# Rework of the kernel's tail: last output pair on TensorE, final gating and residual add on VectorE and GpSimd, final stores, and one reordered weight split in the last attention head

A Trainium2 kernel in raw Bass, reviewed for correctness before it was run.

## The reference

~~~python
import math
import jax, jax.numpy as jnp
from jax import lax
import numpy as np
D_MODEL = 2048
BATCH = 1
SEQ = 256
DEPTH = 2
GRID_W = 64
CTX_LEN = 256
N_MIXERS = 2
EPS = 1e-6
GLA_HEADS = 4
GLA_KEY_DIM = D_MODEL // 2
GLA_VAL_DIM = D_MODEL
GLA_DK = GLA_KEY_DIM // GLA_HEADS
GLA_DV = GLA_VAL_DIM // GLA_HEADS
GLA_GATE_RANK = 16
GLA_GATE_NORM = 16.0
GLA_CHUNK = 64
GLA_IN_DIM = 2 * GLA_KEY_DIM + 2 * GLA_VAL_DIM
DIFF_HEAD_DIM = 128
DIFF_HEADS = D_MODEL // (2 * DIFF_HEAD_DIM)
DIFF_VAL_DIM = 2 * DIFF_HEAD_DIM
DIFF_WIDTH = DIFF_HEADS * DIFF_VAL_DIM
DIFF_IN_DIM = 4 * DIFF_WIDTH
Q_BLOCK = 128
ROPE_BASE = 10000.0
kernel_name = "hybrid_gla_diffattn_prefix_dit"
def rmsnorm(x, w):
    xf = x.astype(jnp.float32)
    y = xf * lax.rsqrt(jnp.mean(xf * xf, axis=-1, keepdims=True) + EPS)
    return (y * w.astype(jnp.float32)).astype(x.dtype)
def adaln(cond, w, b):
    m = jax.nn.silu(cond) @ w + b
    return jnp.split(m, 3, axis=-1)
def axial_rope_tables(n_tokens):
    rows_n = n_tokens // GRID_W
    row = jnp.repeat(jnp.arange(rows_n), GRID_W).astype(jnp.float32)
    col = jnp.tile(jnp.arange(GRID_W), rows_n).astype(jnp.float32)
    half = DIFF_HEAD_DIM // 2
    inv_freq = ROPE_BASE ** (-jnp.arange(0, half, 2, dtype=jnp.float32) / half)
    ang_r = row[:, None] * inv_freq
    ang_c = col[:, None] * inv_freq
    ang = jnp.concatenate([ang_r, ang_r, ang_c, ang_c], axis=-1)
    return jnp.cos(ang), jnp.sin(ang)
def apply_axial_rope(t, cos, sin):
    q4 = DIFF_HEAD_DIM // 4
    x1, x2, x3, x4 = t[..., :q4], t[..., q4:2 * q4], t[..., 2 * q4:3 * q4], t[..., 3 * q4:]
    rot = jnp.concatenate([-x2, x1, -x4, x3], axis=-1)
    cb = cos[None, :, None, None, :]
    sb = sin[None, :, None, None, :]
    return (t * cb + rot * sb).astype(t.dtype)
def gla_scan(q, k, v, log_a, s0):
    b_, t_, h_, _ = q.shape
    dv = v.shape[-1]
    n = t_ // GLA_CHUNK
    def chunks(t):
        return t.astype(jnp.float32).reshape(b_, n, GLA_CHUNK, h_, t.shape[-1]).transpose(1, 0, 3, 2, 4)
    lower = jnp.tril(jnp.ones((GLA_CHUNK, GLA_CHUNK), dtype=bool))
    def step(S, inp):
        qc, kc, vc, ac = inp
        bcum = jnp.cumsum(ac, axis=-2)
        o_inter = jnp.einsum('bhid,bhde->bhie', qc * jnp.exp(bcum), S)
        rel = bcum[:, :, :, None, :] - bcum[:, :, None, :, :]
        decay = jnp.exp(jnp.where(lower[:, :, None], rel, -jnp.inf))
        scores = jnp.einsum('bhid,bhjd,bhijd->bhij', qc, kc, decay)
        o_intra = jnp.einsum('bhij,bhje->bhie', scores, vc)
        b_last = bcum[:, :, -1:, :]
        S_new = jnp.exp(b_last[:, :, 0, :])[..., None] * S + jnp.einsum(
            'bhjd,bhje->bhde', kc * jnp.exp(b_last - bcum), vc)
        return S_new, o_inter + o_intra
    s_fin, o = lax.scan(step, s0, (chunks(q), chunks(k), chunks(v), chunks(log_a)))
    o = o.transpose(1, 0, 3, 2, 4).reshape(b_, t_, h_, dv)
    return o, s_fin
def gla_bidir(q, k, v, la_f, la_b, s0_f, s0_b):
    o_f, s_f = gla_scan(q, k, v, la_f, s0_f)
    fl = lambda t: jnp.flip(t, axis=1)
    o_b, s_b = gla_scan(fl(q), fl(k), fl(v), fl(la_b), s0_b)
    return o_f + fl(o_b), s_f, s_b
def gla_mixer(h, hc, w_in, gate_a1, gate_a2, gate_b, gn_w, w_out, need_ctx):
    def project(t):
        bt, tt = t.shape[:2]
        p = t @ w_in
        q, k, v, g = jnp.split(p, [GLA_KEY_DIM, 2 * GLA_KEY_DIM, 2 * GLA_KEY_DIM + GLA_VAL_DIM], axis=-1)
        q = q.reshape(bt, tt, GLA_HEADS, GLA_DK) * (GLA_DK ** -0.5)
        k = k.reshape(bt, tt, GLA_HEADS, GLA_DK)
        v = v.reshape(bt, tt, GLA_HEADS, GLA_DV)
        tf = t.astype(jnp.float32)
        las = [(jax.nn.log_sigmoid((tf @ gate_a1[d]) @ gate_a2[d] + gate_b[d]) / GLA_GATE_NORM
                ).reshape(bt, tt, GLA_HEADS, GLA_DK) for d in range(2)]
        return q, k, v, g, las[0], las[1]
    def finish(o, g):
        bt, tt = o.shape[:2]
        o = rmsnorm(o, gn_w).reshape(bt, tt, GLA_VAL_DIM).astype(g.dtype)
        return (o * jax.nn.silu(g)) @ w_out
    b_ = h.shape[0]
    zeros = jnp.zeros((b_, GLA_HEADS, GLA_DK, GLA_DV), jnp.float32)
    qc, kc, vc, gc, lafc, labc = project(hc)
    o_c, s_f, s_b = gla_bidir(qc, kc, vc, lafc, labc, zeros, zeros)
    q, k, v, g, laf, lab = project(h)
    o, _, _ = gla_bidir(q, k, v, laf, lab, s_f, s_b)
    y = finish(o, g)
    yc = finish(o_c, gc) if need_ctx else None
    return y, yc
def diff_attend(qb, k_all, v_all, lam):
    s = jnp.einsum('bqhmd,bkhmd->bhmqk', qb, k_all) * (DIFF_HEAD_DIM ** -0.5)
    p = jax.nn.softmax(s, axis=-1)
    a = p[:, :, 0] - lam * p[:, :, 1]
    return jnp.einsum('bhqk,bkhe->bqhe', a, v_all)
def diff_mixer(h, hc, w_in, qn_w, kn_w, lam_v, subln_w, w_out, lambda_init, cos, sin, need_ctx):
    def project(t):
        bt, tt = t.shape[:2]
        q, k, v, g = jnp.split(t @ w_in, 4, axis=-1)
        q = rmsnorm(q.reshape(bt, tt, DIFF_HEADS, 2, DIFF_HEAD_DIM), qn_w)
        k = rmsnorm(k.reshape(bt, tt, DIFF_HEADS, 2, DIFF_HEAD_DIM), kn_w)
        v = v.reshape(bt, tt, DIFF_HEADS, DIFF_VAL_DIM)
        return q, k, v, g
    lv = lam_v.astype(jnp.float32)
    lam = jnp.exp(jnp.sum(lv[0] * lv[1])) - jnp.exp(jnp.sum(lv[2] * lv[3])) + lambda_init
    q, k, v, g = project(h)
    q = apply_axial_rope(q, cos, sin)
    k = apply_axial_rope(k, cos, sin)
    qc, kc, vc, gc = project(hc)
    f32 = jnp.float32
    k_all = jnp.concatenate([k, kc], axis=1).astype(f32)
    v_all = jnp.concatenate([v, vc], axis=1).astype(f32)
    b_, s_ = h.shape[:2]
    nblk = s_ // Q_BLOCK
    q_blocks = q.astype(f32).reshape(b_, nblk, Q_BLOCK, DIFF_HEADS, 2, DIFF_HEAD_DIM).transpose(1, 0, 2, 3, 4, 5)
    o = lax.map(lambda qb: diff_attend(qb, k_all, v_all, lam), q_blocks)
    o = o.transpose(1, 0, 2, 3, 4).reshape(b_, s_, DIFF_HEADS, DIFF_VAL_DIM)
    def finish(o, g):
        bt, tt = o.shape[:2]
        o = (rmsnorm(o, subln_w) * (1.0 - lambda_init)).reshape(bt, tt, DIFF_WIDTH).astype(g.dtype)
        return (o * jax.nn.silu(g)) @ w_out
    y = finish(o, g)
    yc = None
    if need_ctx:
        o_c = diff_attend(qc.astype(f32), kc.astype(f32), vc.astype(f32), lam)
        yc = finish(o_c, gc)
    return y, yc
def setup_inputs(seed: int = 0) -> dict:
    key = jax.random.key(seed)
    ks = jax.random.split(key, 24)
    n_a = (DEPTH + N_MIXERS - 1) // N_MIXERS
    n_b = DEPTH // N_MIXERS
    nrm = jax.random.normal
    f32 = jnp.float32
    D = D_MODEL
    return {
        "x": nrm(ks[0], (BATCH, SEQ, D), f32),
        "c": nrm(ks[1], (BATCH, D), f32),
        "ctx": nrm(ks[2], (BATCH, CTX_LEN, D), f32),
        "c_ctx": nrm(ks[3], (D,), f32),
        "norm_w": 1.0 + 0.02 * nrm(ks[4], (DEPTH, D), f32),
        "ada_w": nrm(ks[5], (DEPTH, D, 3 * D), f32) * D ** -0.5,
        "ada_b": 0.02 * nrm(ks[6], (DEPTH, 3 * D), f32),
        "gla_w_in": nrm(ks[7], (n_a, D, GLA_IN_DIM), f32) * D ** -0.5,
        "gla_gate_a1": nrm(ks[8], (n_a, 2, D, GLA_GATE_RANK), f32) * D ** -0.5,
        "gla_gate_a2": nrm(ks[9], (n_a, 2, GLA_GATE_RANK, GLA_KEY_DIM), f32) * GLA_GATE_RANK ** -0.5,
        "gla_gate_b": 0.1 * nrm(ks[10], (n_a, 2, GLA_KEY_DIM), f32),
        "gla_gn_w": 1.0 + 0.02 * nrm(ks[11], (n_a, GLA_DV), f32),
        "gla_w_out": nrm(ks[12], (n_a, GLA_VAL_DIM, D), f32) * GLA_VAL_DIM ** -0.5,
        "diff_w_in": nrm(ks[13], (n_b, D, DIFF_IN_DIM), f32) * D ** -0.5,
        "diff_qn_w": 1.0 + 0.02 * nrm(ks[14], (n_b, 2, DIFF_HEAD_DIM), f32),
        "diff_kn_w": 1.0 + 0.02 * nrm(ks[15], (n_b, 2, DIFF_HEAD_DIM), f32),
        "diff_lam": 0.1 * nrm(ks[16], (n_b, 4, DIFF_HEAD_DIM), f32),
        "diff_subln_w": 1.0 + 0.02 * nrm(ks[17], (n_b, DIFF_VAL_DIM), f32),
        "diff_w_out": nrm(ks[18], (n_b, DIFF_WIDTH, D), f32) * DIFF_WIDTH ** -0.5,
    }
def reference(x, c, ctx, c_ctx, norm_w, ada_w, ada_b,
              gla_w_in, gla_gate_a1, gla_gate_a2, gla_gate_b, gla_gn_w, gla_w_out,
              diff_w_in, diff_qn_w, diff_kn_w, diff_lam, diff_subln_w, diff_w_out):
    cos, sin = axial_rope_tables(x.shape[1])
    for i in range(DEPTH):
        last = i == DEPTH - 1
        j = i // N_MIXERS
        shift, scale, gate = adaln(c, ada_w[i], ada_b[i])
        shift_c, scale_c, gate_c = adaln(c_ctx, ada_w[i], ada_b[i])
        h = rmsnorm(x, norm_w[i]) * (1.0 + scale[:, None]) + shift[:, None]
        hc = rmsnorm(ctx, norm_w[i]) * (1.0 + scale_c) + shift_c
        if i % N_MIXERS == 0:
            y, yc = gla_mixer(h, hc, gla_w_in[j], gla_gate_a1[j], gla_gate_a2[j], gla_gate_b[j],
                              gla_gn_w[j], gla_w_out[j], not last)
        else:
            lambda_init = 0.8 - 0.6 * math.exp(-0.3 * i)
            y, yc = diff_mixer(h, hc, diff_w_in[j], diff_qn_w[j], diff_kn_w[j], diff_lam[j],
                               diff_subln_w[j], diff_w_out[j], lambda_init, cos, sin, not last)
        x = x + gate[:, None] * y
        if not last:
            ctx = ctx + gate_c * yc
    return x
_drawn_inputs = setup_inputs
def setup_inputs(seed=0):
    import zlib
    import numpy as np
    out = dict(_drawn_inputs(seed))
    spreads = {}
    factors = {'norm_w': 3.164,
     'gla_gn_w': 5.721,
     'diff_qn_w': 8.0,
     'diff_kn_w': 8.0,
     'diff_subln_w': 8.0}
    for name, (base, spread) in spreads.items():
        noise = np.random.default_rng([zlib.crc32(name.encode()), seed]).standard_normal(out[name].shape)
        drawn = base * np.exp(spread * noise) if base else spread * noise
        out[name] = __import__('jax').numpy.asarray(drawn.astype(out[name].dtype))
    for name, factor in factors.items():
        out[name] = (out[name] * factor).astype(out[name].dtype)
    return out
~~~

## The kernel before

This version passed the check below.

Parts that the change does not touch are left out, as marked.

~~~python
import math
from contextlib import ExitStack
import numpy as np
import concourse.bass as bass
from concourse import mybir
F32 = mybir.dt.float32
F32R = mybir.dt.float32r
I32 = mybir.dt.int32
ACT = mybir.ActivationFunctionType
ALU = mybir.AluOpType
AX = mybir.AxisListType
P = 128
D = 2048
NT = 4
TOK = NT * P
X0, X1, C0, C1 = range(NT)
NK = D // P
CW = 512
PAIRS = NK // 2
RING = 4
EPS = 1e-6
GRID_W = 64
ROPE_BASE = 10000.0
G_HEADS, G_DK, G_DV, G_RANK = 4, 256, 512, 16
G_NORM = 16.0
HALF = 64
A_HEADS, A_D, A_DV = 8, 128, 256
LAMBDA_INIT = 0.8 - 0.6 * math.exp(-0.3)
OUT0 = 3 * G_HEADS
DIFF = OUT0 + 4
OUT1 = DIFF + 2 * A_HEADS
CHUNKS = OUT1 + 4
QUADS = 32
HALF_COLS = D // 2
HALVES = 8
WEIGHS = HALVES * NK
# ... lines 37 to 73 left out
WEIGH_AT = weigh_table()
FIRST_HALF, LAST_HALF = 2 * SCALE1, 2 * SCALE1 + 1
SUM_AT = {i: WEIGH_AT[NK * i + NK - 1] - (0 if i == LAST_HALF else 2) for i in (FIRST_HALF, LAST_HALF)}
SUM_OUT = SUM_AT[FIRST_HALF] + 4
FOLDS = 9
def folded(i, folds=FOLDS):
    return 16 * (FOLDS * sum(n not in SUM_AT for n in range(i)) + folds)
GROUP = 2
STARTS = NK // GROUP
PER_GROUP = QUADS // STARTS
EARLY = 3
LAG = 3
# ... lines 86 to 92 left out
ACT_TILES = (5, 7, 9, 11, 13, 15)
OPEN = -1
OPEN_TILES = G_HEADS - 1
# ... lines 96 to 129 left out
V_C, V_CCTX, V_NORM, V_GATEB, V_GN, V_LAM, V_SUB, V_ROWS = 0, 16, 32, 64, 80, 84, 88, 90
class Steps:
    def __init__(self, eng, sem):
        self.eng, self.sem, self.n = eng, sem, 0
    def step(self, ins):
        ins.then_inc(self.sem, 1)
        self.n += 1
    def wait(self):
        self.eng.wait_ge(self.sem, self.n)
def build(nc, io, out):
    with ExitStack() as ctx:
        def sb(name, shape, dt=F32):
            return ctx.enter_context(nc.sbuf_tensor(name, shape, dt))
        def sem(name):
            return ctx.enter_context(nc.semaphore(name))
# ... lines 145 to 248 left out
        bank = [ctx.enter_context(nc.psum_tensor(f"bank{i}", [P, CW], F32)) for i in range(8)]
        def x1_bank(k):
            return bank[(4, 5, 6, 4)[k % 4]]
        LATE, ROW = ((4, 5), (7, 4)), (6, 5)
# ... lines 253 to 270 left out
        half_sum, half_out = sem("half_sum"), sem("half_out")
        fold, bias_in, shift_in = sem("fold"), sem("bias_in"), sem("shift_in")
        d2_ok = sem("d2_ok")
        ada_taken = sem("ada_taken")
        w_hi_ok = sem("w_hi_ok")
        w_split = sem("w_split")
        pair_done = sem("pair_done")
        acc_ok = sem("acc_ok")
        open_t, open_out = sem("open_t"), sem("open_out")
        freed = [sem(f"freed{i}") for i in range(NT)]
        sq_ok = sem("sq_ok")
        mean_ok = sem("mean_ok")
        rs_ok = sem("rs_ok")
        xn_ok = sem("xn_ok")
        xt_ok = sem("xt_ok")
        xT_dve, xT_act = sem("xT_dve"), sem("xT_act")
        ident_in = sem("ident_in")
        rs_diag, rs_row_t, rs_out = sem("rs_diag"), sem("rs_row_t"), sem("rs_out")
        def moved(k):
            if k in ACT_TILES:
                return xT_act, ACT_TILES.index(k) + 1
            return xT_dve, k + 1 - sum(i < k for i in ACT_TILES)
        a1_t = sem("a1_t")
        hf_ok = sem("hf_ok")
        zeros_ok = sem("zeros_ok")
        hi_ok = sem("hi_ok")
        acts_ok = sem("acts_ok")
        a1_hi_ok, a1_ok, z_ok, zT_ok = (sem(n) for n in ("a1_hi_ok", "a1_ok", "z_ok", "zT_ok"))
        logit_ok = sem("logit_ok")
        logit_out = sem("logit_out")
        ln_ok = sem("ln_ok")
        d_ok = sem("d_ok")
        e_ok = sem("e_ok")
        til_ok = sem("til_ok")
        unit_done = sem("unit_done")
        at_ok, at_hi_ok, at_split = sem("at_ok"), sem("at_hi_ok"), sem("at_split")
        v_hi_ok, v_split = sem("v_hi_ok"), sem("v_split")
# ... lines 308 to 310 left out
        gate_dram = nc.dram_tensor("gate_dram", (2, 2, D), F32, kind="Internal").ap()
        shift_dram = nc.dram_tensor("shift_dram", (2, D), F32, kind="Internal").ap()
        fold_dram = nc.dram_tensor("fold_dram", (P, 2, HALF_COLS), F32, kind="Internal").ap()
# ... lines 314 to 316 left out
        kt_t = sem("kt_t")
        kT_hi_ok, kT_ok = sem("kT_hi_ok"), sem("kT_ok")
        q_ok = sem("q_ok")
        qt_t = sem("qt_t")
        qT_hi_ok, qT_ok = sem("qT_hi_ok"), sem("qT_ok")
        s_ok = sem("s_ok")
        max_ok = sem("max_ok")
        p_ok = sem("p_ok")
        a_ok = sem("a_ok")
        at_t = sem("at_t")
        aT_hi_ok, v1_hi_ok = sem("aT_hi_ok"), sem("v1_hi_ok")
        aT_ok = sem("aT_ok")
        pv_ok = sem("pv_ok")
        ut0_t, uT0_ok = sem("ut0_t"), sem("uT0_ok")
        ut_t = sem("ut_t")
        u1T_ok = sem("u1T_ok")
        lam_t, lam_pr_ok, lam_e, lam_ok = sem("lam_t"), sem("lam_pr_ok"), sem("lam_e"), sem("lam_ok")
        y_ok = sem("y_ok")
        y_out = [sem(f"y_out{i}") for i in range(2)]
        last_half = sem("last_half")
        dve_step = sem("dve_step")
        act_step = sem("act_step")
        block = ctx.enter_context(nc.Block())
        CONSTS = 3 * 16 + 2
        @block.sync
        def _(sp):
            sp.sem_inc(w_split, RING)
            sp.sem_inc(pair_done, RING)
            aw0 = io["ada_w"][0].rearrange("(k p) (s n) -> p k s n", p=P, n=D)
            def startup_quad(n):
                slot = startup_slot(n)
                if 5 <= n < 9:
                    sp.wait_ge(xt_ok, NK)
                elif 9 <= n < 11:
                    sp.wait_ge(ada_used, n - 8)
                elif n >= 11:
                    sp.wait_ge(ada_used, n - 5)
                g, i = n // PER_GROUP, n % PER_GROUP
                cols = slice(g * GROUP * P, (g + 1) * GROUP * P)
                quad = quad_slot[slot].rearrange("p j (a n) -> p (j a) n", n=GROUP * P)
                per = 8 // GROUP
                for k in range(per):
                    sp.dma_start(quad[:, 2 * k:2 * k + 2], aw0[:, per * i + k, 0:2, cols]).then_inc(ada_in[slot], 16)
            def modulation_tile(m):
                i, k = m // NK, m % NK
                layer, part = ((0, 2), (1, 0), (1, 1), (1, 2))[i // 2]
                if m < 2:
                    sp.wait_ge(ada_used, QUADS)
                else:
                    sp.wait_ge(weighed, m - 1)
                first = part * D + i % 2 * HALF_COLS
                sp.dma_start(ada_tile[:, m % 2], io["ada_w"][layer][k * P:(k + 1) * P, first:first + HALF_COLS])\
                    .then_inc(tile_in[m % 2], 16)
            sp.dma_start(ident[:], io["ident"]).then_inc(ident_in, 16)
            for t in range(NT):
                src = io["x"][0] if t < C0 else io["ctx"][0]
                sp.dma_start(u[:, t, :], src[(t % 2) * P:(t % 2 + 1) * P, :]).then_inc(x_in[t], 16)
                if t == 1:
                    for dst, src in (
# ... lines 376 to 378 left out
                    ):
                        sp.dma_start(dst, src).then_inc(vec_in, 16)
            def load_pair(c, p, parts):
                s = seq(c, p) % RING
                sp.wait_ge(w_split, seq(c, p) + 1)
                for dst, src in parts(p, raw[:, s]):
                    sp.dma_start(dst, src).then_inc(raw_in[s], 16)
            def side_by_side(w, first, second, width2=CW // 2):
                n = CW // 2
                def parts(p, slot):
                    return [(slot[:, :, n:n + width2], w[:, 2 * p:2 * p + 2, bass.ds(second, width2)]),
                            (slot[:, :, 0:n], w[:, 2 * p:2 * p + 2, bass.ds(first, n)])]
                return parts
            def one_range(w, first):
                def parts(p, slot):
                    return [(slot, w[:, 2 * p:2 * p + 2, bass.ds(first, CW)])]
# ... lines 395 to 415 left out
            def gla_head(h, following):
                if h > 0:
                    sp.wait_ge(logit_ok, h * 4)
                for row in range(0, P, G_RANK):
                    dr = row // (2 * G_RANK) % 2
# ... lines 421 to 442 left out
            gla_head(0, q_and_k(1))
            for h in range(1, G_HEADS - 1):
                gla_head(h, q_and_k(h + 1))
            gla_head(G_HEADS - 1, one_range(wo, 0))
            for j in range(0, 3):
                out0(j, one_range(wo, (j + 1) * CW))
            out0(3, k_and_v(0))
            for h in range(0, A_HEADS - 1):
                attention_head(h, k_and_v(h + 1))
            def out1(i):
                def parts(p, slot):
                    j, kp = out1_pair(i * PAIRS + p)
                    return [(slot, w1[:, 2 * kp:2 * kp + 2, j * CW:(j + 1) * CW])]
                return parts
            attention_head(A_HEADS - 1, out1(0))
            for i in range(3):
                load_chunk(i + OUT1, out1(i), out1(i + 1))
            load_chunk(CHUNKS - 1, out1(3), None)
            sp.wait_ge(y_ok, 3 * 2 + 2)
            sp.dma_start(out[0][P:2 * P, 3 * CW:7 * CW // 2], yrow[:, 3, 0:CW // 2]).then_inc(y_out[1], 16)
        @block.gpsimd
        def _(pool):
            pool.memset(ones[:], 1.0).then_inc(const_in, 1)
            pool.memset(silu_p[:, :, 2:32], 0.0).then_inc(const_in, 1)
            for layer, cond in ((0, 0), (0, 1), (1, 0)):
                pool.dma_start(gate_dram[layer, cond:cond + 1], io["ada_b"][layer:layer + 1, 2 * D:3 * D])\
                    .then_inc(bias_in, 16)
            for cond in range(2):
                pool.dma_start(shift_dram[cond:cond + 1], io["ada_b"][1:2, 0:D]).then_inc(bias_in, 16)
            def fold_half(i):
                conds, half = 2 if i < 2 * GATE1 else 1, slice(i % 2 * HALF_COLS, (i % 2 + 1) * HALF_COLS)
                rows = fold_dram[:, 0:conds]
                pool.wait_ge(weighed, NK * (i + 1))
                pool.dma_start(rows, ada_acc[:, 0:conds]).then_inc(fold, 16)
                pool.wait_ge(fold, folded(i, 1))
                if i < 3:
                    pool.wait_ge(weighed, NK * (i + 1) + 8)
                for n, left in enumerate((64, 32, 16, 8, 4, 2)):
                    pool.dma_start(rows[0:left], rows[left:2 * left], accum_op=ALU.add,
                                   max_dma_last_dim=4 * HALF_COLS).then_inc(fold, 16)
                    pool.wait_ge(fold, folded(i, 2 + n))
                if i // 2 == SHIFT1:
                    total = shift_dram[:, half]
                else:
                    total = gate_dram[0 if i // 2 == GATE0 else 1, 0:conds, half]
                for row in range(2):
                    pool.dma_start(total, rows[row], accum_op=ALU.add, max_dma_last_dim=4 * HALF_COLS).then_inc(fold, 16)
                    pool.wait_ge(fold, folded(i, 8 + row))
            pool.wait_ge(hf_ok, NK)
            pool.memset(d1m[:], 0.0).then_inc(zeros_ok, 1)
            pool.memset(d2m[:], 0.0).then_inc(zeros_ok, 1)
            pool.wait_ge(bias_in, 16 * 5)
            for i in range(HALVES):
                if i not in SUM_AT:
                    fold_half(i)
        @block.scalar
        def _(act):
            st = Steps(act, act_step)
            def log_and_exp():
                act.preload_act_table_set("natural_log_exp_and_others")
            def split(c, p):
                s, w = seq(c, p) % RING, width(c)
                act.wait_ge(raw_in[s], landed(c, p))
                act.wait_ge(pair_done, seq(c, p) + 1)
                act.activation(w_hi[:, s, :, 0:w], raw[:, s, :, 0:w], ACT.Copy).then_inc(w_hi_ok, 1)
                if SUM_OUT == c * PAIRS + p:
                    half_rows()
            def splits(c, ps):
                for p in ps:
                    split(c, p)
            def rsqrt(n, width):
                act.wait_ge(mean_ok, n)
                st.step(act.activation(stat[:, 3, 0:width], stat[:, 1, 0:width], ACT.Ln))
                st.wait()
                act.activation(stat[:, 2, 0:width], stat[:, 3, 0:width], ACT.Exp, scale=-0.5).then_inc(rs_ok, 1)
            def row_squares(tiles):
# ... lines 519 to 583 left out
            def decays(h, n):
# ... lines 585 to 592 left out
                act.activation(g_tot[:], b.rearrange("p (t s) -> p t s", s=P)[:, :, last], ACT.Exp,
                               scale=1.0 / G_NORM)
                st.wait()
                act.activation(q2, q2, ACT.Exp, scale=1.0 / G_NORM).then_inc(e_ok, 1)
            def head_columns_out(h):
# ... lines 598 to 601 left out
            def high_out0(p):
                for k in (2 * p, 2 * p + 1):
                    act.wait_ge(uT0_ok, k + 1)
                    act.wait_ge(pair_done, seq(OUT0 - 1, p) + (1 + RING))
                    act.activation(hi[:, k, :], uT0[:, k // 4, k % 4], ACT.Copy).then_inc(hi_ok, 1)
            def high_last(i):
                act.wait_ge(ut0_t, 12 + i + 1)
                act.activation(hi[:, 12 + i, :], bank[4 + i % 3][:], ACT.Copy,
                               scale=cols1[:, V_GN + i:V_GN + i + 1]).then_inc(hi_ok, 1)
            def gla_head(h, first):
                c = h * 3
                if not first:
# ... lines 614 to 625 left out
                for n in range(4):
                    act.wait_ge(logit_out, h * 4 + (n + 1))
                    st.step(act.activation(ln_t[:, n], bcum[:, n], ACT.Abs))
                    st.wait()
                    st.step(act.activation(ln_t[:, n], ln_t[:, n], ACT.Exp, scale=-1.0))
                    st.wait()
                    act.activation(ln_t[:, n], ln_t[:, n], ACT.Ln, bias=1.0).then_inc(ln_ok, 1)
                splits(c + 1, range(4, 6))
# ... lines 634 to 638 left out
                for t in range(NT):
                    if t == NT - 1:
                        act.wait_ge(pair_done, seq(c + 1, PAIRS - 1) + (1 + RING))
                    else:
                        act.wait_ge(acc_ok, h * 9 + (3 + t + 1))
                    act.activation(v_sb[:, t], bank[t][:], ACT.Copy).then_inc(freed[t], 1)
                splits(c + 2, range(3, 5))
# ... lines 646 to 772 left out
            BATCH = G_HEADS + 3
# ... lines 774 to 785 left out
            def values_high(h):
                for i, t in enumerate(kv_order(h)):
                    if i == NT - 1:
                        act.wait_ge(pair_done, seq(h * 2 + DIFF, PAIRS - 1) + (1 + RING))
                    else:
                        act.wait_ge(acc_ok, h * 4 + 3 * DIFF + (i + 1))
                    act.activation(v1_hi[:, t], bank[t][:, A_DV:CW], ACT.Copy).then_inc(v1_hi_ok, 1)
            def high_out1(p):
                for k in (2 * p, 2 * p + 1):
# ... lines 795 to 797 left out
                    else:
                        act.wait_ge(u1T_ok, A_HEADS)
                    act.activation(hi[:, k, 0:2 * P], uT1[:, k], ACT.Copy).then_inc(hi_ok, 1)
            def rope_rows():
                act.wait_ge(acts1_ok[1], NK)
# ... lines 803 to 859 left out
            splits(OUT1 + 1, range(3, 7))
            weights_high(A_HEADS - 1)
            splits(OUT1 + 1, range(7, 8))
            splits(OUT1 + 2, range(0, 1))
            rsqrt(A_HEADS * 3 + BATCH, 2)
            splits(OUT1 + 2, range(1, 5))
            high_out1(7)
            splits(OUT1 + 2, range(5, 8))
            def store(j):
                act.wait_ge(y_ok, j * 2 + 2)
                for t in range(2):
                    act.dma_start(out[0][t * P:(t + 1) * P, bass.ds(j * CW, CW)], yrow[:, 2 * (j % 2) + t]).then_inc(y_out[j % 2], 16)
            splits(OUT1 + 3, range(4))
            store(0)
            store(1)
            splits(OUT1 + 3, range(4, 6))
            store(2)
            splits(OUT1 + 3, range(6, 8))
            act.wait_ge(y_ok, 3 * 2 + 1)
            act.dma_start(out[0][0:P, 3 * CW:D], yrow[:, 2]).then_inc(y_out[1], 16)
            act.wait_ge(y_ok, 3 * 2 + 3)
            act.dma_start(out[0][P:2 * P, 7 * CW // 2:D], yrow[:, 3, CW // 2:CW]).then_inc(y_out[1], 16)
            for i in range(2):
                act.wait_ge(y_out[i], 4 * 16 + 16 * i)
        @block.tensor
        def _(pe):
            def startup_quads(from_, to):
                per = 8 // GROUP
                for n in range(from_, to):
                    slot, g, i = startup_slot(n), n // PER_GROUP, n % PER_GROUP
                    pe.wait_ge(ada_in[slot], quad_landed(n))
                    if i == 0 and g > 0:
                        pe.wait_ge(ada_taken, g)
                    quad = quad_slot[slot].rearrange("p j (a n) -> p (j a) n", n=GROUP * P)
                    for k in range(per):
                        for m in range(2):
                            row = 32 * (2 * (k % 2) + m)
                            last = pe.matmul(bank[6][row:row + 32, 0:GROUP * P], silu_p[:, per * i + k, :],
                                             quad[:, 2 * k + m, :], start=(i == 0 and k < 2),
# ... lines 899 to 930 left out
            ALL = tuple((t, t) for t in range(NT))
            def project_pair(c, p, tiles, rows_stationary, frees=None, acts=None, halves=range(2), more=False, parts=()):
                s = seq(c, p) % RING
                pe.wait_ge(w_split, seq(c, p) + (1 + RING))
                for j in halves:
# ... lines 936 to 940 left out
                    for t, b in tiles:
# ... lines 942 to 951 left out
                        if k == NK - 1 and (more or (t, b) != tiles[-1]):
                            last.then_inc(acc_ok, 2 if len(tiles) == 3 and t == 1 else 1)
                    if j == 1 and not more:
                        last.then_inc(pair_done, 1)
# ... lines 956 to 981 left out
            def gate_weight_transposes():
# ... lines 983 to 987 left out
                last.then_inc(a1_t, 1)
            def first_pair(p, tiles=ALL, halves=range(2), more=False):
                if p == 0:
                    pe.wait_ge(*moved(NK - 1))
                    pe.wait_ge(*moved(NK - 2))
                project_pair(0, p, tiles, False, acts=0, halves=halves, more=more)
            def gate_columns(g):
# ... lines 995 to 998 left out
                for k in (2 * g, 2 * g + 1):
# ... lines 1000 to 1002 left out
                    if k % 2 == 0:
                        first.then_inc(pair_done, 1)
                if k == NK - 1:
                    last.then_inc(z_ok, 1)
# ... lines 1007 to 1087 left out
            DIAG = {X0: (6, 0), X1: (6, 384), C0: (4, 256), C1: (5, 384)}
# ... lines 1089 to 1117 left out
            READ = {X0: ((C0, 0, 0), (C1, 1, 0), (X0, 2, 0), (X1, 2, 256)),
# ... lines 1119 to 1250 left out
            def query_transposes(h):
                pe.wait_ge(q_ok, h + 1)
                for m in range(2):
                    for t in range(2):
# ... lines 1255 to 1257 left out
            def attention_scores(h):
                pe.wait_ge(qT_ok, h + 1)
                pe.wait_ge(kT_ok, h * 2 + 2)
                for i in range(4):
# ... lines 1262 to 1264 left out
                    pe.matmul(bank[4 + i][:], q_hi, kT_hi[:, m], start=False, stop=False)
                    pe.matmul(bank[4 + i][:], q_lo, kT_hi[:, m], start=False, stop=True).then_inc(s_ok, 1)
            def weight_transposes(h):
                pe.wait_ge(a_ok, h * 2 + 2)
# ... lines 1269 to 1306 left out
            def output_pair(s):
# ... lines 1308 to 1310 left out
                for e in range(2):
                    k, wh, wl = 2 * kp + e, w_hi[:, p % RING, e], w_lo[:, p % RING, e]
                    if j < 2:
                        pe.wait_ge(acts_ok, 2 * NK + k + 1)
                    for t in range(2):
                        b = OUT1_BANKS[j][t]
                        if k == 0 and j != 2:
                            pe.wait_ge(freed[b], BANKS1 + j // 2)
                        x = slice(t * P, (t + 1) * P)
                        for i, (a, w) in enumerate(((hi[:, k, x], wl), (hi[:, k, x], wh), (lo[:, k, x], wh))):
                            last = pe.matmul(bank[b][:], a, w, start=(k == 0 and i == 0), stop=(k == NK - 1 and i == 2))
                        if k == NK - 1 and t == 0:
                            last.then_inc(acc_ok, 1)
                last.then_inc(pair_done, 1)
            def last_output_pair():
                s = 4 * PAIRS - 1
                j, kp = out1_pair(s)
                p = s % PAIRS
                pe.wait_ge(w_split, seq(CHUNKS - 1, p) + (1 + RING))
                for t in range(2):
                    x, out_ = slice(t * P, (t + 1) * P), bank[OUT1_BANKS[j][t]][:]
                    for e in range(2):
                        k, wh, wl = 2 * kp + e, w_hi[:, p % RING, e], w_lo[:, p % RING, e]
                        for i, (a, w) in enumerate(((hi[:, k, x], wl), (hi[:, k, x], wh), (lo[:, k, x], wh))):
                            last = pe.matmul(out_, a, w, start=False, stop=(e == 1 and i == 2))
                    last.then_inc(acc_ok if t == 0 else last_half, 1)
            behind_last = {1: key_transposes, 3: query_transposes, 5: attention_scores, 10: weight_transposes,
                           12: attention_outputs, 16: output_transposes}
            for s in range(4 * PAIRS - 1):
                output_pair(s)
                if s in behind_last:
                    behind_last[s](A_HEADS - 1)
            last_output_pair()
        @block.vector
        def _(dve):
            st = Steps(dve, dve_step)
            def complete(n, c, t, tiles=NT):
                if t == tiles - 1:
                    dve.wait_ge(pair_done, seq(c, PAIRS - 1) + (1 + RING))
                else:
                    dve.wait_ge(acc_ok, n + (3 if tiles == 3 and t == 1 else t + 1))
            def low(c, p):
                s, w = seq(c, p) % RING, width(c)
                dve.wait_ge(w_hi_ok, seq(c, p) + 1)
# ... lines 1355 to 1378 left out
            def add_last_half():
                dve.wait_ge(half_sum, 2)
                dve.wait_ge(half_out, 1)
                dve.tensor_tensor(ada_rows[:], ada_rows[:], bank[7][:], ALU.add).then_inc(half_out, 1)
            def lows(c, ps):
                for p in ps:
                    low(c, p)
            def newton(width, done=None):
                v, r, s = (stat[:, i, 0:width] for i in (1, 2, 3))
                st.step(dve.tensor_tensor(s, r, r, ALU.mult))
                st.wait()
                st.step(dve.tensor_tensor(s, s, v, ALU.mult))
                st.wait()
                st.step(dve.tensor_scalar(s, s, -0.5, 1.5, ALU.mult, ALU.add))
                st.wait()
                refined = dve.tensor_tensor(r, r, s, ALU.mult)
                if done is not None:
                    refined.then_inc(done, 1)
                    dve.wait_ge(done, 1)
                else:
                    st.step(refined)
                    st.wait()
            def mean_squares(width, count):
                dve.tensor_scalar(stat[:, 1, 0:width], stat[:, 0, 0:width], 1.0 / count, EPS, ALU.mult, ALU.add)\
# ... lines 1403 to 1416 left out
            def take_group(g):
                dve.wait_ge(mod_sum, g + 1)
                tiles = slice(GROUP * g, GROUP * (g + 1))
                dve.tensor_tensor(mod[:, 0:2, tiles],
                                  bank[6][:, 0:4 * GROUP].rearrange("p (n s m) -> p s n m", s=2, m=2),
                                  cols2[:, 0:2 * NK].rearrange("p (s k) -> p s k", s=2)[:, :, tiles].unsqueeze(3)
                                  .broadcast_to([P, 2, GROUP, 2]), ALU.add).then_inc(ada_taken, 1)
            def take_columns(s):
                dve.wait_ge(mod_sum, STARTS + 1)
                dve.tensor_tensor(mod[:, s - 1].rearrange("p (j n) m -> p j n m", j=4),
                                  bank[7][:, 0:32].rearrange("p (n j m) -> p j n m", j=4, m=2),
                                  cols2[:, s * NK:(s + 1) * NK].rearrange("p (j n) -> p j n", j=4).unsqueeze(3)
                                  .broadcast_to([P, 4, 4, 2]), ALU.add).then_inc(ada_taken, 1)
            def scale_columns(layer, taken):
                dve.wait_ge(ada_taken, taken)
                s = mod[:, 2 * layer + 1]
                w = cols1[:, V_NORM + layer * NK:V_NORM + (layer + 1) * NK].unsqueeze(2).broadcast_to([P, NK, 2])
                st.step(dve.scalar_tensor_tensor(s, s, 1.0, w, ALU.add, ALU.mult))
                st.wait()
            def columns_out(ks):
                for k in ks:
# ... lines 1438 to 1454 left out
            def scale_group(g):
# ... lines 1456 to 1460 left out
                st.step(dve.scalar_tensor_tensor(s, s, 1.0, w, ALU.add, ALU.mult))
                st.wait()
            def keys_partly(g, i):
                dve.wait_ge(open_t, OPEN_TILES * g + i + 1)
# ... lines 1465 to 1488 left out
            columns_out(range(6, 7))
            st.wait()
            st.step(dve.tensor_scalar(lam[:, 3:4], lam[:, 2:3], LAMBDA_INIT, None, ALU.add))
            columns_out(range(8, NK, 2))
# ... lines 1493 to 1547 left out
            DIAG = {X0: (2, 0), X1: (2, 384), C0: (0, 256), C1: (1, 384)}
# ... lines 1549 to 1678 left out
            def last_tiles(m):
# ... lines 1680 to 1684 left out
                for t in (2 * m, 2 * m + 1):
                    y = y_part[:, t] if m == 0 else y_last[t - 2]
                    x1 = u[:, t, 3 * CW:D]
                    dve.wait_ge(freed[t], c + 1)
                    dve.tensor_tensor(x1, y, x1, ALU.add).then_inc(x1_ok, 1)
            def norm1(m):
                dve.wait_ge(sq_ok, NT + NT * G_HEADS + 3 * NT + 2 * m + 2)
                st.step(dve.tensor_reduce(stat[:, 0, 0:2], x1_sq[:, 2 * m:2 * m + 2], AX.X, ALU.add))
                st.wait()
                inverse_rms(G_HEADS + 2 + m, 2, D)
                dve.tensor_tensor(diag1[:, 2 * m:2 * m + 2], ident[:].unsqueeze(1).broadcast_to([P, 2, P]),
# ... lines 1696 to 1702 left out
            def remainder1(m, k):
                dve.wait_ge(hi1_ok[m], k + 1)
                x = slice(m * 2 * P, (m + 1) * 2 * P)
                dve.scalar_tensor_tensor(lo[:, k, x], x1T[:, k, x], mod[:, 2, k, m:m + 1],
                                         hi[:, k, x].bitcast(F32), ALU.add, ALU.subtract).then_inc(acts1_ok[m], 1)
            def normed1(m, ks):
                for k in ks:
# ... lines 1710 to 1757 left out
            def flat(v):
                return v.rearrange("p a b -> p (a b)")
            def rotate(n, tmp, i, normed_into, between):
                a, b = tmp
                dve.tensor_tensor(a, n, rope[:, i], ALU.mult)
                st.step(swapped(b, n, rope[:, i + 1]))
                lows(*between)
                st.wait()
                return dve.tensor_tensor(normed_into, a, b, ALU.add)
            def squares(dst, src, groups):
                st.step(dve.tensor_tensor(dst, src, src, ALU.mult))
                st.wait()
                st.step(dve.tensor_reduce(stat[:, 0, 0:groups],
                                          flat(dst).rearrange("p (g d) -> p g d", g=groups), AX.X, ALU.add))
                st.wait()
            BATCH = G_HEADS + 3
            def keys(h):
# ... lines 1775 to 1791 left out
                low(c + 1, 5)
                st.wait()
                if h == 0:
                    rope_tables()
# ... lines 1796 to 1809 left out
            def queries(h):
# ... lines 1811 to 1817 left out
                else:
                    lows(c + 1, range(0, 2))
                low(c + 1, 2)
                if h == A_HEADS - 1:
                    low_out1(2)
                for t in range(2):
                    complete(h * 4 + (3 * DIFF + 3), c, t, 2)
                    b = 2 * (h % 2) + t
                    dve.tensor_copy(qg[:, t], bank[b][:]).then_inc(freed[b], 1)
                dve.wait_ge(freed[b], qg_freed(h) + 1)
                q_raw = qg[:, :, 0:256]
                squares(q_t, q_raw, 4)
                inverse_rms(h * 3 + (BATCH + 2), 4, A_D)
                rs = stat[:, 2, 0:4].rearrange("p (t m) -> p t m", m=2)
                for m in range(2):
                    last = dve.tensor_tensor(q_raw[:, :, m * P:(m + 1) * P], q_raw[:, :, m * P:(m + 1) * P],
                                             rs[:, :, m:m + 1].broadcast_to([P, 2, P]), ALU.mult)
                st.step(last)
                st.wait()
                rotate(q_raw, (q_t, q_u), 0, q_t, (c + 1, range(3, 4))).then_inc(q_ok, 1)
            def keys_out(h):
                for m in range(2):
                    dve.wait_ge(kT_hi_ok, h * 2 + (m + 1))
                    dve.tensor_tensor(kT_lo[:, m], bank[4 + m][:], kT_hi[:, m].bitcast(F32), ALU.subtract)\
                        .then_inc(kT_ok, 1)
            def queries_out(h):
                dve.wait_ge(qT_hi_ok, h + 1)
                dve.tensor_tensor(qT_lo[:].rearrange("p m n -> p (m n)"), bank[6][:],
                                  qT_hi[:].bitcast(F32).rearrange("p m n -> p (m n)"), ALU.subtract).then_inc(qT_ok, 1)
            def maxima(h):
                for i in range(4):
                    dve.wait_ge(s_ok, h * 4 + (i + 1))
                    st.step(dve.tensor_reduce(smx[:, 3, i:i + 1], bank[4 + i][:], AX.X, ALU.max))
                    st.wait()
                    dve.tensor_scalar(smx[:, 0, i:i + 1], smx[:, 3, i:i + 1], -(A_D ** -0.5), None, ALU.mult)\
                        .then_inc(max_ok, 1)
            def weights(h, t):
                s0, s1 = smx[:, 2, 2 * t:2 * t + 1], smx[:, 2, 2 * t + 1:2 * t + 2]
                dve.wait_ge(p_ok, h * 4 + (2 * t + 2))
                st.step(dve.reciprocal(smx[:, 2, 2 * t:2 * t + 2], smx[:, 1, 2 * t:2 * t + 2]))
                st.wait()
                st.step(dve.tensor_tensor(s1, s1, lam[:, 3:4], ALU.mult))
                st.wait()
                st.step(dve.tensor_scalar(probs[:, t, 1], probs[:, t, 1], s1, None, ALU.mult))
                st.wait()
                dve.scalar_tensor_tensor(probs[:, t, 0], probs[:, t, 0], s0, probs[:, t, 1], ALU.mult,
                                         ALU.subtract).then_inc(a_ok, 1)
# ... lines 1865 to 1869 left out
            def gated(h):
                dve.wait_ge(pv_ok, h + 1)
                st.step(dve.tensor_copy(flat(o1), bank[6][:]))
                st.wait()
                squares(q_u, o1, 2)
                inverse_rms(h * 3 + (BATCH + 3), 2, A_DV)
# ... lines 1876 to 1928 left out
            def result(j):
                if j >= 2:
                    dve.wait_ge(y_out[j % 2], 32)
                for t in range(2):
                    y, b = yrow[:, 2 * (j % 2) + t], OUT1_BANKS[j][t]
                    if t == 0:
                        dve.wait_ge(acc_ok, j + (3 * DIFF + 4 * A_HEADS + 1))
                    else:
                        dve.wait_ge(pair_done, seq(OUT1, OUT1_DONE[j]) + RING)
                    gated_y = dve.tensor_tensor(y, bank[b][:], gate1[:, j * CW:(j + 1) * CW], ALU.mult)
                    if j == 2:
                        st.step(gated_y)
                        st.wait()
                    else:
                        gated_y.then_inc(freed[b], 1)
                        dve.wait_ge(freed[b], BANKS1 + j // 2 + 1)
                    dve.tensor_tensor(y, y, u[:, t, j * CW:(j + 1) * CW], ALU.add).then_inc(y_ok, 1)
            lows(OUT1 + 3, range(0, 1))
            dve.wait_ge(gate1_in, 16)
            result(0)
            low(OUT1 + 3, 1)
            result(1)
            low(OUT1 + 3, 2)
            result(2)
            lows(OUT1 + 3, range(3, 8))
            def last_result():
                j = 3
                dve.wait_ge(y_out[j % 2], 32)
                dve.wait_ge(acc_ok, j + (3 * DIFF + 4 * A_HEADS + 1))
                for n, (t, first, cols) in enumerate(((0, 0, CW), (1, 0, CW // 2), (1, CW // 2, CW // 2))):
                    y = yrow[:, 2 * (j % 2) + t, first:first + cols]
                    at_ = slice(j * CW + first, j * CW + first + cols)
                    if n == 1:
                        dve.wait_ge(last_half, 1)
                    st.step(dve.tensor_tensor(y, bank[OUT1_BANKS[j][t]][:, first:first + cols], gate1[:, at_], ALU.mult))
                    st.wait()
                    dve.tensor_tensor(y, y, u[:, t, at_], ALU.add).then_inc(y_ok, 1)
            last_result()
INPUTS = ("x", "c", "ctx", "c_ctx", "norm_w", "ada_w", "ada_b", "gla_w_in", "gla_gate_a1", "gla_gate_a2",
          "gla_gate_b", "gla_gn_w", "gla_w_out", "diff_w_in", "diff_qn_w", "diff_kn_w", "diff_lam",
          "diff_subln_w", "diff_w_out")
def constants():
    n = 2 * P
    row = np.repeat(np.arange(n // GRID_W), GRID_W).astype(np.float32)
    col = np.tile(np.arange(GRID_W), n // GRID_W).astype(np.float32)
    half = A_D // 2
    freq = (np.float32(ROPE_BASE) ** (-np.arange(0, half, 2, dtype=np.float32) / np.float32(half))).astype(np.float32)
    ang = np.concatenate([row[:, None] * freq] * 2 + [col[:, None] * freq] * 2, axis=1)
    sign = np.tile(np.repeat(np.float32([-1, 1]), A_D // 4), 2)
    j, i = np.arange(P)[:, None], np.arange(P)[None, :]
    part, row = np.arange(P) // 32, np.arange(P)[:, None] % 32
    two = row == np.arange(4)[None, :] % 2
    j_of, m_of = np.arange(8)[None, :] // 2, np.arange(8)[None, :] % 2
    return {
        "cos": np.tile(np.cos(ang), (1, 2)).astype(np.float32),
        "sin": np.tile(np.sin(ang) * sign, (1, 2)).astype(np.float32),
# ... lines 1985 to 1991 left out
def kernel(**inputs):
# ... lines 1993 to 1996 left out
    for name, a in list((n, inputs[n]) for n in INPUTS) + list(constants().items()):
        a = np.ascontiguousarray(a)
        arrays[f"in_{name}"] = a
        io[name] = nc.dram_tensor(f"in_{name}", a.shape, mybir.dt.from_np(a.dtype), kind="ExternalInput").ap()
    out = nc.dram_tensor("result", (1, 2 * P, D), F32, kind="ExternalOutput").ap()
# ... lines 2002 to 2004 left out
~~~

## The change

The change shortens the path after the last weight pair. TensorE finishes the last token tile's chunk as two column halves with a signal after each, so VectorE can start gating before the whole chunk is done. The residual adds of the first two parts move to GpSimd, so VectorE goes straight on to the next gating, and each store waits for the engine that finished its part. In the last attention head, one weight split is placed in a VectorE waiting gap.

~~~diff
--- before.py
+++ after.py
@@ -285,8 +285,12 @@
         xt_ok = sem("xt_ok")
         xT_dve, xT_act = sem("xT_dve"), sem("xT_act")
         ident_in = sem("ident_in")
         rs_diag, rs_row_t, rs_out = sem("rs_diag"), sem("rs_row_t"), sem("rs_out")
+        LAST_PARTS = ((0, 0, CW), (1, 0, CW // 2), (1, CW // 2, CW // 2))
+        def last_part(n):
+            t, first, cols = LAST_PARTS[n]
+            return yrow[:, 2 + t, first:first + cols], slice(3 * CW + first, 3 * CW + first + cols)
         def moved(k):
             if k in ACT_TILES:
                 return xT_act, ACT_TILES.index(k) + 1
             return xT_dve, k + 1 - sum(i < k for i in ACT_TILES)
@@ -331,8 +335,9 @@
         ut_t = sem("ut_t")
         u1T_ok = sem("u1T_ok")
         lam_t, lam_pr_ok, lam_e, lam_ok = sem("lam_t"), sem("lam_pr_ok"), sem("lam_e"), sem("lam_ok")
         y_ok = sem("y_ok")
+        last_gated, y_last_ok = sem("last_gated"), sem("y_last_ok")
         y_out = [sem(f"y_out{i}") for i in range(2)]
         last_half = sem("last_half")
         dve_step = sem("dve_step")
         act_step = sem("act_step")
@@ -457,9 +462,9 @@
             attention_head(A_HEADS - 1, out1(0))
             for i in range(3):
                 load_chunk(i + OUT1, out1(i), out1(i + 1))
             load_chunk(CHUNKS - 1, out1(3), None)
-            sp.wait_ge(y_ok, 3 * 2 + 2)
+            sp.wait_ge(y_last_ok, 2)
             sp.dma_start(out[0][P:2 * P, 3 * CW:7 * CW // 2], yrow[:, 3, 0:CW // 2]).then_inc(y_out[1], 16)
         @block.gpsimd
         def _(pool):
             pool.memset(ones[:], 1.0).then_inc(const_in, 1)
@@ -494,8 +499,12 @@
             pool.wait_ge(bias_in, 16 * 5)
             for i in range(HALVES):
                 if i not in SUM_AT:
                     fold_half(i)
+            for n in range(2):
+                y, at_ = last_part(n)
+                pool.wait_ge(last_gated, n + 1)
+                pool.tensor_tensor(y, y, u[:, LAST_PARTS[n][0], at_], ALU.add).then_inc(y_last_ok, 1)
         @block.scalar
         def _(act):
             st = Steps(act, act_step)
             def log_and_exp():
@@ -874,11 +883,11 @@
             store(1)
             splits(OUT1 + 3, range(4, 6))
             store(2)
             splits(OUT1 + 3, range(6, 8))
+            act.wait_ge(y_last_ok, 1)
+            act.dma_start(out[0][0:P, 3 * CW:D], yrow[:, 2]).then_inc(y_out[1], 16)
             act.wait_ge(y_ok, 3 * 2 + 1)
-            act.dma_start(out[0][0:P, 3 * CW:D], yrow[:, 2]).then_inc(y_out[1], 16)
-            act.wait_ge(y_ok, 3 * 2 + 3)
             act.dma_start(out[0][P:2 * P, 7 * CW // 2:D], yrow[:, 3, CW // 2:CW]).then_inc(y_out[1], 16)
             for i in range(2):
                 act.wait_ge(y_out[i], 4 * 16 + 16 * i)
         @block.tensor
@@ -1326,15 +1335,16 @@
                 s = 4 * PAIRS - 1
                 j, kp = out1_pair(s)
                 p = s % PAIRS
                 pe.wait_ge(w_split, seq(CHUNKS - 1, p) + (1 + RING))
-                for t in range(2):
-                    x, out_ = slice(t * P, (t + 1) * P), bank[OUT1_BANKS[j][t]][:]
-                    for e in range(2):
-                        k, wh, wl = 2 * kp + e, w_hi[:, p % RING, e], w_lo[:, p % RING, e]
-                        for i, (a, w) in enumerate(((hi[:, k, x], wl), (hi[:, k, x], wh), (lo[:, k, x], wh))):
-                            last = pe.matmul(out_, a, w, start=False, stop=(e == 1 and i == 2))
-                    last.then_inc(acc_ok if t == 0 else last_half, 1)
+                for t, e, first, cols in ((0, 0, 0, CW), (0, 1, 0, CW), (1, 0, 0, CW),
+                                          (1, 1, 0, CW // 2), (1, 1, CW // 2, CW // 2)):
+                    x, n = slice(t * P, (t + 1) * P), slice(first, first + cols)
+                    k, wh, wl = 2 * kp + e, w_hi[:, p % RING, e, n], w_lo[:, p % RING, e, n]
+                    for i, (a, w) in enumerate(((hi[:, k, x], wl), (hi[:, k, x], wh), (lo[:, k, x], wh))):
+                        last = pe.matmul(bank[OUT1_BANKS[j][t]][:, n], a, w, start=False, stop=(e == 1 and i == 2 and first + cols == CW))
+                    if e == 1:
+                        last.then_inc(acc_ok if t == 0 else last_half, 1)
             behind_last = {1: key_transposes, 3: query_transposes, 5: attention_scores, 10: weight_transposes,
                            12: attention_outputs, 16: output_transposes}
             for s in range(4 * PAIRS - 1):
                 output_pair(s)
@@ -1832,10 +1842,12 @@
                 for m in range(2):
                     last = dve.tensor_tensor(q_raw[:, :, m * P:(m + 1) * P], q_raw[:, :, m * P:(m + 1) * P],
                                              rs[:, :, m:m + 1].broadcast_to([P, 2, P]), ALU.mult)
                 st.step(last)
+                if h == A_HEADS - 1:
+                    low(c + 1, 3)
                 st.wait()
-                rotate(q_raw, (q_t, q_u), 0, q_t, (c + 1, range(3, 4))).then_inc(q_ok, 1)
+                rotate(q_raw, (q_t, q_u), 0, q_t, (c + 1, range(3, 3 if h == A_HEADS - 1 else 4))).then_inc(q_ok, 1)
             def keys_out(h):
                 for m in range(2):
                     dve.wait_ge(kT_hi_ok, h * 2 + (m + 1))
                     dve.tensor_tensor(kT_lo[:, m], bank[4 + m][:], kT_hi[:, m].bitcast(F32), ALU.subtract)\
@@ -1954,16 +1966,19 @@
             def last_result():
                 j = 3
                 dve.wait_ge(y_out[j % 2], 32)
                 dve.wait_ge(acc_ok, j + (3 * DIFF + 4 * A_HEADS + 1))
-                for n, (t, first, cols) in enumerate(((0, 0, CW), (1, 0, CW // 2), (1, CW // 2, CW // 2))):
-                    y = yrow[:, 2 * (j % 2) + t, first:first + cols]
-                    at_ = slice(j * CW + first, j * CW + first + cols)
-                    if n == 1:
-                        dve.wait_ge(last_half, 1)
-                    st.step(dve.tensor_tensor(y, bank[OUT1_BANKS[j][t]][:, first:first + cols], gate1[:, at_], ALU.mult))
-                    st.wait()
-                    dve.tensor_tensor(y, y, u[:, t, at_], ALU.add).then_inc(y_ok, 1)
+                for n, (t, first, cols) in enumerate(LAST_PARTS):
+                    y, at_ = last_part(n)
+                    if n > 0:
+                        dve.wait_ge(last_half, n)
+                    gated_y = dve.tensor_tensor(y, bank[OUT1_BANKS[j][t]][:, first:first + cols], gate1[:, at_], ALU.mult)
+                    if n < 2:
+                        gated_y.then_inc(last_gated, 1)
+                    else:
+                        st.step(gated_y)
+                        st.wait()
+                        dve.tensor_tensor(y, y, u[:, t, at_], ALU.add).then_inc(y_ok, 1)
             last_result()
 INPUTS = ("x", "c", "ctx", "c_ctx", "norm_w", "ada_w", "ada_b", "gla_w_in", "gla_gate_a1", "gla_gate_a2",
           "gla_gate_b", "gla_gn_w", "gla_w_out", "diff_w_in", "diff_qn_w", "diff_kn_w", "diff_lam",
           "diff_subln_w", "diff_w_out")
~~~

## The check

The check is the build for the chip, then a run in the instruction-level simulator with its race detector on. The run must end, and the outputs must be finite and agree with the reference within bounds. The ways it can end:

A. it passes
B. a data race: two accesses to the same memory (SBUF, PSUM or DRAM) that nothing orders, a PSUM bank conflict among them
C. a semaphore race: a wait that different increments can meet, or an increment or clear that is not ordered with a wait and can change what the wait sees
D. deadlock or hang: instructions wait on each other for ever, whether the build finds the cycle, the simulator stops, or the run times out
E. NaN or inf turns up in an output or on the way
F. wrong values: finite, but they differ from the reference by more than the check allows
G. a read of memory that was never written or still holds another tile's data, or an access out of bounds
H. the build refuses the kernel: no space, an operand or instruction that the hardware rules do not allow, or a check of the builder such as low-precision accumulation
I. the chip stops the program with an error

## The review, before the run

**Riskiest place: the second bank of the last chunk.** `last_output_pair` now runs the tuples `(1, 1, 0, CW // 2)` and `(1, 1, CW // 2, CW // 2)`. Both write `bank[OUT1_BANKS[j][t]][:, n]` with t = 1, which is one 2 KiB PSUM bank over all 128 partitions. After the first half, `last.then_inc(acc_ok if t == 0 else last_half, 1)` raises `last_half` to 1, and TensorE goes straight into three more matmuls on columns 256–511 with no wait.

In `last_result`, part n = 1 does `dve.wait_ge(last_half, n)`, which is satisfied at 1. It then reads `bank[OUT1_BANKS[j][t]][:, first:first + cols]`, columns 0–255 of that bank. The bytes are disjoint, but nothing orders this read against the second half's three matmuls.

The Trainium skill's PSUM page says a TensorE write and a VectorE read in the same bank and quadrant collide even at disjoint columns, and that guarding must be by bank and quadrant. In the old code `last_half` rose only after the whole bank was finished, so both VectorE reads were safe.

**Do they overlap in time?** At about one column per 2.4 GHz cycle:
- After `acc_ok`, TensorE needs three 512-column matmuls (about 640 ns) and three 256-column ones (about 320 ns) before `last_half` is 1.
- VectorE's part 0 takes roughly 660 ns, so it is already waiting at that point.
- Its read then starts while TensorE has about 320 ns of writes left in the same bank.

A happens-before check or a time-based check would both see the pair.

**Accumulation flags.** All these matmuls use `start=False`, so written-bits stay set and sums accumulate. `stop` is set only when `first + cols == CW`, so the first half is read while the bank's group is still open. Hardware allows a synchronised mid-group read. It is a smaller worry in the simulator.

**Semaphore counts.**
- `acc_ok`: still one increment, at t = 0, e = 1. VectorE's threshold is unchanged.
- `last_half`: two increments from TensorE, waits at 1 and 2. Safe.
- `last_gated`: two increments from VectorE, GpSimd waits 1 and 2. Safe.
- `y_last_ok`: two increments from GpSimd in order. ScalarE waits 1, sync waits 2. Safe.
- `y_ok`: six from `result(0..2)` and one from part 2. ScalarE waits `3 * 2 + 1` = 7. Safe.
- `y_out[1]`: 32 from `store(1)` plus three stores of 16 is 80, matching `4 * 16 + 16 * i`.

**`yrow` reuse.** VectorE waits `y_out[1]` ≥ 32 before overwriting rows 2 and 3. GpSimd writes only after `last_gated`, so it inherits that order. Its columns 0–255 of row 3 are disjoint from VectorE's part 2. Each DMA waits for the semaphore of the engine that completed its columns.

**`u` on GpSimd.** VectorE wrote the residual in `last_tiles`, long before. The norm passes and the later gated instruction precede `last_gated`. GpSimd reads SBUF only, in fp32, and never PSUM.

**GpSimd progress.** Its new waits come after all `fold_half` calls, which depend on nothing in this tail. No cycle.

**Moved split.** For the last head, `low(c + 1, 3)` runs before `st.wait()`, and `range(3, 3)` removes it from `rotate`. It executes once, in the same order relative to other splits. Only VectorE-local instructions lie between the old and new positions, so no new cross-engine dependency arises.

**Shapes and numerics.** `w_hi[:, p % RING, e, n]` and the output slice agree at 512 or 256 columns. Product terms and their order per column are the same, and the three parts cover both tiles' 512 columns. `last_part` uses `3 * CW`, equal to the old `j * CW`.

The place that deserves the least trust is the part-1 PSUM read after `last_half` ≥ 1.

Chances: A 22, B 66, C 2, D 2, E 1, F 1, G 2, H 2, I 2.

Forecast: B

## The result

The version failed with a data race.

~~~text
PsumBankConflict: PSUM bank conflict (core 0): DVE READ(bank1) and the earlier PE WRITE(bank1) both use PSUM bank 1, partitions 0-31, and nothing orders them: the earlier instruction is PE instruction #7189 and engine DVE is only synchronized with PE instructions through #7186. Two engines may not access one 2048-byte PSUM bank within the same 32-partition quadrant at the same time, reads included and whether or not their bytes overlap (here partitions 0-127 on PE and 0-127 on DVE): the bank is one single-ported RAM per partition and the hardware does not arbitrate. On trn2 the NEFF runs to completion and NRT reports TRAINIUM_NC_ERROR_TYPE_PSUM_COLLISION (NRT_EXEC_COMPLETED_WITH_ERR, code 1004), a colliding read can return corrupted data and a colliding Activation or DVE write is mostly dropped; measured for every pairing of a PE write, an Activation read or write and a DVE read or write in one block, clean across quadrants and across banks. Order the two with a semaphore wait, or put them on different banks. (neuron-cc's scheduler fences such pairs, in a pass concourse does not run; Tile serializes the accesses to each PSUM bank.)
Prior Instruction I-11577 :  PE Matmult out=[dt.float32@bank1_set+256:[[512, 128], [1, 256]]] in=[dt.float32r@w_hi_set+3840:[[4096, 128], [1, 256]], dt.float32r@acts_lo_set+7808:[[8192, 128], [1, 128]]] start_tensor_calc=False stop_tensor_calc=True tile_size=(128, 128) tile_position=(0, 0)  update:S[last_half]++1
Current Instruction I-14877 : DVE TensorTensor wait:S[last_half]>=1 out=[dt.float32@work_set+7680:[[10752, 128], [1, 256]]] in=[dt.float32@bank1_set:[[512, 128], [1, 256]], dt.float32@ada_w_set+1536:[[4096, 128], [1, 256]]] op=AluOpType.mult  update:S[last_gated]++1
~~~

## The repair

A later version passed the same check. Against the failing version:

~~~diff
--- before.py
+++ after.py
@@ -1330,26 +1330,25 @@
                             last = pe.matmul(bank[b][:], a, w, start=(k == 0 and i == 0), stop=(k == NK - 1 and i == 2))
                         if k == NK - 1 and t == 0:
                             last.then_inc(acc_ok, 1)
                 last.then_inc(pair_done, 1)
             def last_output_pair():
                 s = 4 * PAIRS - 1
                 j, kp = out1_pair(s)
                 p = s % PAIRS
                 pe.wait_ge(w_split, seq(CHUNKS - 1, p) + (1 + RING))
-                for t, e, first, cols in ((0, 0, 0, CW), (0, 1, 0, CW), (1, 0, 0, CW),
-                                          (1, 1, 0, CW // 2), (1, 1, CW // 2, CW // 2)):
-                    x, n = slice(t * P, (t + 1) * P), slice(first, first + cols)
-                    k, wh, wl = 2 * kp + e, w_hi[:, p % RING, e, n], w_lo[:, p % RING, e, n]
-                    for i, (a, w) in enumerate(((hi[:, k, x], wl), (hi[:, k, x], wh), (lo[:, k, x], wh))):
-                        last = pe.matmul(bank[OUT1_BANKS[j][t]][:, n], a, w, start=False, stop=(e == 1 and i == 2 and first + cols == CW))
-                    if e == 1:
-                        last.then_inc(acc_ok if t == 0 else last_half, 1)
+                for t in range(2):
+                    x, out_ = slice(t * P, (t + 1) * P), bank[OUT1_BANKS[j][t]][:]
+                    for e in range(2):
+                        k, wh, wl = 2 * kp + e, w_hi[:, p % RING, e], w_lo[:, p % RING, e]
+                        for i, (a, w) in enumerate(((hi[:, k, x], wl), (hi[:, k, x], wh), (lo[:, k, x], wh))):
+                            last = pe.matmul(out_, a, w, start=False, stop=(e == 1 and i == 2))
+                    last.then_inc(acc_ok if t == 0 else last_half, 1)
             behind_last = {1: key_transposes, 3: query_transposes, 5: attention_scores, 10: weight_transposes,
                            12: attention_outputs, 16: output_transposes}
             for s in range(4 * PAIRS - 1):
                 output_pair(s)
                 if s in behind_last:
                     behind_last[s](A_HEADS - 1)
             last_output_pair()
         @block.vector
         def _(dve):
@@ -1963,20 +1962,20 @@
             low(OUT1 + 3, 2)
             result(2)
             lows(OUT1 + 3, range(3, 8))
             def last_result():
                 j = 3
                 dve.wait_ge(y_out[j % 2], 32)
                 dve.wait_ge(acc_ok, j + (3 * DIFF + 4 * A_HEADS + 1))
                 for n, (t, first, cols) in enumerate(LAST_PARTS):
                     y, at_ = last_part(n)
-                    if n > 0:
-                        dve.wait_ge(last_half, n)
+                    if n == 1:
+                        dve.wait_ge(last_half, 1)
                     gated_y = dve.tensor_tensor(y, bank[OUT1_BANKS[j][t]][:, first:first + cols], gate1[:, at_], ALU.mult)
                     if n < 2:
                         gated_y.then_inc(last_gated, 1)
                     else:
                         st.step(gated_y)
                         st.wait()
                         dve.tensor_tensor(y, y, u[:, t, at_], ALU.add).then_inc(y_ok, 1)
             last_result()
 INPUTS = ("x", "c", "ctx", "c_ctx", "norm_w", "ada_w", "ada_b", "gla_w_in", "gla_gate_a1", "gla_gate_a2",
~~~

## Which parts matter

Each of these was run through the same check:

- only the part of the repair at lines 1339 to 1346 (from `for t, e, first, cols in ((0, 0, 0, CW), (0, 1, 0, CW), (1, 0, 0, CW),`) of the failing version: deadlocked ("DeadlockException: Deadlock detected! / simulate(): machine quiescent with 7 timeline(s) still parked — deadlock: /   core 0 I-14876: parked on SemWait { wait: SyncWait { sync_type: semaphore, id: 228, ant_name: Some("last_half"), wait_mode: sem_ge_imm, wait_value: Some(2), wait_reg: None }, receive_overhead_ns: 7 }")
- only the part of the repair at lines 1972 to 1973 (from `if n > 0:`) of the failing version: failed with a data race, as before

## Why

**The fault.** The last chunk's PSUM bank for the second token tile (t = 1) gets its final matmuls in two column halves, and VectorE is released after the first half while TensorE is still writing the second half into the same bank.

In `last_output_pair`, the tuples `(1, 1, 0, CW // 2), (1, 1, CW // 2, CW // 2)` both target `bank[OUT1_BANKS[j][t]][:, n]` with t = 1. Each tuple issues three matmuls. `last.then_inc(acc_ok if t == 0 else last_half, 1)` now fires after each of them, because both have e == 1. So `last_half` becomes 1 with three matmuls into that bank still to come, and 2 after those.

In `last_result`, part n = 1 runs `dve.wait_ge(last_half, n)`, which is a wait for 1. Its `tensor_tensor` then reads columns 0 to 255 of that bank.

**How the message follows.**
- The current instruction carries `wait:S[last_half]>=1`, reads 256 columns of bank 1 and updates `last_gated`. That is part n = 1, since part n = 0 does not wait on `last_half` and part n = 2 updates no `last_gated`.
- The prior instruction writes `bank1_set+256`, has `stop_tensor_calc=True` and updates `last_half`. That is the third matmul of the second half, PE #7189.
- VectorE is ordered after PE only through #7186. The gap is 7189 − 7186 = 3, exactly the second half's matmuls. So #7186 is the matmul that raised `last_half` to 1.

The bytes are disjoint. The message says overlap does not matter: a bank is one single-ported RAM per partition, and both sides cover partitions 0 to 127.

Part 0 does not meet this problem. The passing version already let VectorE read the t = 0 bank while TensorE could still be writing the t = 1 bank, and that drew no complaint.

**The repair.** It has two parts, and the runs show that both are needed.
- The TensorE part restores whole-bank matmuls for t = 1 and raises `last_half` once, after the last write to the bank. This is the part that removes the conflict: no TensorE write to that bank remains once the semaphore is 1.
- The VectorE part replaces `if n > 0:` and the wait for `n` with one wait for 1 at n = 1. Part n = 2 then follows in VectorE's own order.

The TensorE part alone deadlocked. In code order, VectorE passes n = 1 on `last_half` ≥ 1 and reaches n = 2, which waits for 2. TensorE's only printed increment of `last_half` is in `last_output_pair`, its final call, and it now happens once. VectorE therefore waits for an increment that no code will issue, as the printed `wait_value: Some(2)` shows.

The VectorE part alone still raced, because the wait for 1 is still met by the first half.

Together they cure the fault rather than hide it, since the read is now ordered after every write to the bank. They give up the early start on the half-finished bank.

**Not involved.** The repair leaves in place the GpSimd adds with `last_gated` and `y_last_ok`, the helper `last_part`, the re-pointed stores and the moved `low(c + 1, 3)`. The repaired version passed with all of them.

**Not settled.** The check stopped at this conflict, so nothing shows whether reading the first half before the `stop` matmul would have drawn a complaint of its own. Waiting for `last_half` ≥ 2 at n = 1 while keeping the halves would also order the pair, but that was not run. Only one of the seven parked timelines in the deadlock is printed.

## On a chip

Yes, if the two accesses overlap in time: the Trainium skill's page "PSUM — Partial Sum Buffer" reports, as measured on trn2, that a TensorE write and a VectorE read in one bank and quadrant collide even at disjoint columns, raising `PSUM_COLLISION` (status 1004) and mostly returning wrong data to the reader. The code makes overlap likely, since VectorE is released with three matmuls into the bank still to run, but no chip run is shown.

## The review in hindsight

The review was right in both the letter and the cause. The deciding step was to place the first `last_half` increment against what TensorE still writes: "After the first half, `last.then_inc(acc_ok if t == 0 else last_half, 1)` raises `last_half` to 1, and TensorE goes straight into three more matmuls on columns 256–511 with no wait." The tool's instruction numbers confirm that count of three. It then judged the pair by bank and quadrant instead of by bytes.

The timing section is weaker and was not needed. It takes "about one column per 2.4 GHz cycle", but the message shows `float32r` operands, and no rate for that dtype is given. The tool's complaint rests on missing order ("nothing orders them"), so the static argument was enough. The 22 given to A is large for a pair that the review had already shown to be unordered.

## What to carry to other kernels

When a change splits a matmul's output into column pieces so that a reader can start early, check whether the pieces share a PSUM bank. The Trainium skill's page "PSUM — Partial Sum Buffer" asks for guarding by bank and quadrant, so disjoint columns give no protection. Find the matmul that carries the increment the reader waits for, and count the writes to that bank that come after it. When the number of increments on a semaphore changes, change its waits in the same edit: here restoring the TensorE side alone left a wait for 2 with one increment.
